# A change to a kernel

A Trainium2 kernel in Tile. Each change is traced through the code before it is run; then its result is given, and at the end why.

## The inputs

From the reference program:

~~~python
D_MODEL = 2048
BATCH = 1
SEQ = 256
DEPTH = 1
HEAD_DIM = 128
N_HEADS_SB = 8
N_HEADS_DSA = 8
N_IDX_HEADS = 16
IDX_DIM = 64
TOPK_MAX = 256
D_FF = 5632
CONV_WIDTH = 3
N_BUCKETS = 32
MAX_DISTANCE = 128
Q_BLOCK = 128
EPS = 1e-6
W_SB = N_HEADS_SB * HEAD_DIM
W_DSA = N_HEADS_DSA * HEAD_DIM
IN_SIZES = (W_SB, W_SB, W_SB, W_DSA, W_DSA, W_DSA,
            N_IDX_HEADS * IDX_DIM, IDX_DIM, N_IDX_HEADS, D_MODEL, D_MODEL)
P_IN = 3 * W_SB + 3 * W_DSA + N_IDX_HEADS * IDX_DIM + IDX_DIM + N_IDX_HEADS + 2 * D_MODEL
N_MIXERS = 3
GLA_HEADS = 4
GLA_DK = D_MODEL // 2
GLA_DV = D_MODEL
GLA_HK = GLA_DK // GLA_HEADS
GLA_HV = GLA_DV // GLA_HEADS
GLA_RANK = 16
GLA_TAU = 16.0
GLA_CHUNK = 64
GLA_IN = 2 * GLA_DK + 2 * GLA_DV + GLA_RANK
POOL_WINDOWS = (2, 4, 8, 16)
POOL_GROUPS = 4
POOL_GW = D_MODEL // POOL_GROUPS
DIFF_HEADS = 8
DIFF_HD = D_MODEL // DIFF_HEADS // 2
DIFF_VD = 2 * DIFF_HD
REL_BUCKETS = 32
REL_MAX_DIST = 128
N_GLA = (DEPTH + 2) // N_MIXERS
def setup_inputs(seed=0):
    out = dict(first_inputs(seed))
    for name, value in second_inputs(seed + 1).items():
        if name != "x":
            out[name + "_2"] = value
    return out
def setup_inputs(seed=0):
    import zlib
    import numpy as np
    out = dict(_drawn_inputs(seed))
    spreads = {}
    factors = {'b_ada': 3.927, 'conv_b': 8.0, 'gla_b_a_2': 3.24, 'gla_g_norm_2': 6.832}
    for name, (base, spread) in spreads.items():
        noise = np.random.default_rng([zlib.crc32(name.encode()), seed]).standard_normal(out[name].shape)
        drawn = base * np.exp(spread * noise) if base else spread * noise
        out[name] = __import__('jax').numpy.asarray(drawn.astype(out[name].dtype))
    for name, factor in factors.items():
        out[name] = (out[name] * factor).astype(out[name].dtype)
    return out
~~~

## The kernel

This version passes the check below.

~~~python
from collections import deque
from contextlib import ExitStack
import numpy as np
import concourse.bass as bass
import concourse.tile as tile
from concourse import mybir
from concourse._compat import with_exitstack
F32 = mybir.dt.float32
F32R = mybir.dt.float32r
I32 = mybir.dt.int32
AF = mybir.ActivationFunctionType
ALU = mybir.AluOpType
P = 128
S = 256
D = 2048
KD = D // P
FF = 5632
KF = FF // P
NH = 8
NIX = 16
TOPK = 64
EPS = 1e-6
NEG = -1e30
QSCALE = 128.0 ** -0.5
N_SLOTS = 65
LEVELS = (128, 64, 32, 16, 8, 4, 2, 1)
class Core:
    def __init__(self, ctx, tc, ap):
        self.tc, self.nc, self.ap = tc, tc.nc, ap
        self.wp = ctx.enter_context(tc.tile_pool(name="wp", bufs=3))
        self.cp = ctx.enter_context(tc.tile_pool(name="cp", bufs=1))
        self.sp = ctx.enter_context(tc.tile_pool(name="sp", bufs=3))
        self.ar = ctx.enter_context(tc.tile_pool(name="ar", bufs=1))
        self.dp = ctx.enter_context(tc.tile_pool(name="dp", bufs=1, space=bass.MemoryType.DRAM))
        self.ps = ctx.enter_context(tc.tile_pool(name="ps", bufs=4, space=bass.MemoryType.PSUM))
        self.slots = deque(range(N_SLOTS))
        self.held = {}
        self.bg = deque()
        self.modq = deque()
        self.colq = deque()
        self.rate = self.credit = 0.0
        self.mark = None
        self.dso, self.sbo = [None] * NH, [None] * NH
    def alloc(self, dt=F32):
        i = self.slots.popleft()
        t = self.ar.tile([P, 512], dt, name=f"slot{i}", tag=f"slot{i}", bufs=1)
        self.held[id(t)] = (i, t)
        return t
    def big(self, dt=F32):
        return self.ar.tile([P, 2048], dt, name="big", tag="big", bufs=1)
    def free(self, *ts):
        for t in ts:
            self.slots.append(self.held.pop(id(t))[0])
    def scr(self, n):
        if n <= S:
            return self.sp.tile([P, S], F32, name="t1", tag="t1", bufs=6)
        return self.sp.tile([P, 512], F32, name="t2", tag="t2", bufs=4)[:, :n]
    def acc(self):
        return self.ps.tile([P, 2, S], F32, name="acc", tag="acc", bufs=4)
    def misc(self):
        return self.ps.tile([P, 512], F32, name="misc", tag="misc", bufs=4)
    def pump(self, n=1):
        for _ in range(n):
            if self.bg:
                self.bg.popleft()()
    def drain(self):
        while self.bg:
            self.bg.popleft()()
    def raw(self):
        return self.wp.tile([P, 1024], F32, name="raw", tag="raw", bufs=4)
    def weights(self, src, n):
        nc = self.nc
        with self.tc.high_priority(offset=120):
            raw = self.raw()
            nc.sync.dma_start(raw[:, :n], src)
            hi = self.wp.tile([P, 1024], F32R, name="hi", tag="hi", bufs=4)
            lo = self.wp.tile([P, 1024], F32R, name="lo", tag="lo", bufs=4)
            self.mark = nc.scalar.copy(hi[:, :n], raw[:, :n])
            nc.vector.tensor_sub(lo[:, :n], raw[:, :n], hi[:, :n])
        self.credit += self.rate
        if self.credit >= 1.0:
            self.credit -= 1.0
            self.mod_step()
        return hi, lo
    def tile_mm(self, acc, hi, lo, x, j, first, last):
        def wide(start, stop):
            self.nc.tensor.matmul(acc, hi, x, start=start, stop=stop, skip_group_check=True)
        def narrow(stop):
            self.nc.tensor.matmul(acc[:, 1], lo, x[:, 0], start=False, stop=stop, skip_group_check=True)
        if j % 4 < 2 or first:
            wide(first, False)
            narrow(last)
        else:
            narrow(False)
            wide(False, last)
    def dense_b(self, src, kt, hs, evac, pump=0):
        acc = self.acc()
        k = 0
        while k < kt:
            kn = min(8, kt - k)
            hi, lo = self.weights(src[:, k * P:(k + kn) * P], kn * P)
            for j in range(kn):
                w = slice(j * P, (j + 1) * P)
                self.tile_mm(acc, hi[:, w], lo[:, w], hs[k + j], j, k + j == 0, k + j == kt - 1)
            k += kn
            self.pump(pump)
        evac(acc)
    def mm3(self, out, hi, lo, x, first, last):
        nc = self.nc
        mm = dict(skip_group_check=True)
        nc.tensor.matmul(out, hi, x[:, 0], start=first, stop=False, **mm)
        nc.tensor.matmul(out, hi, x[:, 1], start=False, stop=False, **mm)
        nc.tensor.matmul(out, lo, x[:, 0], start=False, stop=last, **mm)
    def dense_3(self, src, kt, hs, evac, pump=0):
        acc = self.acc()[:, 0]
        for k in range(0, kt, 8):
            hi, lo = self.weights(src[:, k * P:(k + 8) * P], 1024)
            for j in range(8):
                w = slice(j * P, (j + 1) * P)
                self.mm3(acc, hi[:, w], lo[:, w], hs[k + j], k + j == 0, k + j == kt - 1)
            self.pump(pump)
        evac(acc)
    def dense_wide(self, src, kt, hs, evacs, pump=0):
        nc = self.nc
        nn = len(evacs)
        kn = 8 // nn
        accs = [self.acc() for _ in evacs]
        for k0 in range(0, kt, kn):
            hi, lo = self.weights(src[:, k0 * nn * P:(k0 + kn) * nn * P], 1024)
            for j in range(8):
                k, acc = k0 + j // nn, accs[j % nn]
                w = slice(j * P, (j + 1) * P)
                self.tile_mm(acc, hi[:, w], lo[:, w], hs[k], j, k == 0, k == kt - 1)
            self.pump(pump)
        for acc, evac in zip(accs, evacs):
            evac(acc)
    def dense_a(self, src, hs, evac, pump=0):
        nc = self.nc
        a2 = (self.acc(), self.acc())
        for kp in range(KD // 2):
            hi, lo = self.weights(src[:, kp * 1024:(kp + 1) * 1024], 1024)
            for j in range(2):
                k = 2 * kp + j
                w = slice(j * 512, (j + 1) * 512)
                for t in range(2):
                    tt = slice(t * P, (t + 1) * P)
                    o = a2[t].rearrange("p a b -> p (a b)")
                    nc.tensor.matmul(o, hs[k][:, 0, tt], hi[:, w], start=(k == 0), stop=False)
                    nc.tensor.matmul(o, hs[k][:, 0, tt], lo[:, w], start=False, stop=False)
                    nc.tensor.matmul(o, hs[k][:, 1, tt], hi[:, w], start=False, stop=(k == KD - 1))
            if kp % 2:
                self.pump(pump)
        for t in range(2):
            evac(t, a2[t].rearrange("p a b -> p (a b)"))
    def evac_sum(self, out, acc, r=None, scale=1.0):
        nc = self.nc
        t = self.scr(256)
        nc.scalar.copy(t, acc[:, 1])
        nc.vector.tensor_add(out, acc[:, 0], t)
        if r is not None:
            nc.vector.scalar_tensor_tensor(out, out, scale, r, op0=ALU.mult, op1=ALU.mult)
    def put_split(self, dst, src):
        nc = self.nc
        nc.scalar.copy(dst[:, :S], src)
        nc.vector.tensor_sub(dst[:, S:], src, dst[:, :S])
    @staticmethod
    def hl(slot):
        return slot.rearrange("p (a b) -> p a b", a=2)
    def mod_fetch(self, offset=120):
        if not self.modq:
            return
        ci, j = self.modq.popleft()
        with self.tc.high_priority(offset=offset):
            col = self.wp.tile([P, D], F32, name="col", tag="col", bufs=2)
            self.nc.sync.dma_start(col, self.ap["w_ada"][ci * KD + j])
        self.colq.append((ci, j, col))
    def mod_reduce(self):
        ci, j, col = self.colq.popleft()
        n = ci * KD + j
        self.nc.vector.tensor_tensor_reduce(out=col, in0=col, in1=self.c_act, scale=1.0,
                                            scalar=self.vec["b_ada"][:, n:n + 1], op0=ALU.mult, op1=ALU.add,
                                            accum_out=self.mod[ci][:, j:j + 1])
        return ci, j
    def mod_step(self):
        self.mod_fetch()
        if self.colq and (len(self.colq) > 1 or not self.modq):
            self.mod_reduce()
    def stat_begin(self, two=False):
        self.st = self.alloc()
        self.st_two, self.st_n = two, 0
    def stat_add(self, x, k, g=None):
        nc = self.nc
        w = 512 if self.st_two else S
        self.sq = dst = self.st if self.st_n == 0 else self.scr(w)
        nc.scalar.activation(dst[:, :S], x, AF.Square)
        if self.st_two:
            nc.scalar.activation(dst[:, S:], x, AF.Square, scale=g[:, k:k + 1])
        if 0 < self.st_n < KD - 1:
            nc.vector.tensor_add(self.st[:, :w], self.st[:, :w], dst[:, :w])
        self.st_n += 1
        if self.st_n == KD - 2 and self.mark is not None:
            with self.tc.issue_after(self.mark.ins):
                nc.scalar.activation(self.warm, self.eps, AF.Sqrt)
    def rstd(self, out, ms, dim):
        nc = self.nc
        nc.scalar.activation(out, ms, AF.Sqrt, bias=self.eps, scale=1.0 / dim)
        nc.vector.reciprocal(out, out)
    def spread(self, out, col):
        nc = self.nc
        m = self.misc()
        dg = self.scr(256)
        for t in range(2):
            c = slice(t * P, (t + 1) * P)
            nc.vector.tensor_scalar_mul(dg[:, c], self.ident, col[:, t:t + 1])
        nc.tensor.matmul(m[:, :S], self.ones, dg, start=True, stop=True)
        nc.scalar.copy(out, m[:, :S])
    def keep_warm(self, n):
        m = self.misc()
        for _ in range(n):
            self.nc.tensor.matmul(m[:, :P], self.ones, self.ones, start=True, stop=True)
    def token_sums(self, out, parts):
        for i, st in enumerate(parts):
            self.nc.tensor.matmul(out, self.ones, st, start=(i == 0), stop=(i == len(parts) - 1))
    def stat_end(self):
        nc = self.nc
        m = self.misc()
        self.rs = self.alloc()
        r1, r2 = self.rs[:, :S], self.rs[:, S:]
        if not self.st_two:
            self.token_sums(m[:, :S], (self.st[:, :S], self.sq[:, :S]))
            self.keep_warm(20)
            self.free(self.st)
            self.rstd(r1, m[:, :S], D)
            return r1
        for i, st in enumerate((self.st, self.sq)):
            for q in range(4):
                nc.tensor.matmul(m[:, q:q + 1], st[:, q * P:(q + 1) * P], self.ones[:, 0:1],
                                 start=(i == 0 and q == 0), stop=(i == 1 and q == 3), skip_group_check=True)
        self.free(self.st)
        self.rt = self.sp.tile([P, 4], F32, name="rt", tag="rt", bufs=2)
        rt = self.rt
        self.rstd(rt[:, :2], m[:, :2], D)
        nc.vector.tensor_mul(rt[:, 2:4], rt[:, :2], rt[:, :2])
        nc.vector.tensor_mul(rt[:, 2:4], rt[:, 2:4], m[:, 2:4])
        self.rstd(rt[:, 2:4], rt[:, 2:4], D)
        nc.vector.tensor_mul(rt[:, 2:4], rt[:, 2:4], rt[:, :2])
        self.spread(r2, rt[:, 2:4])
        self.spread(r1, rt[:, :2])
        return r1, r2
    def h_mod(self, x, k, rstd, g, sh):
        nc = self.nc
        u = self.scr(256)
        gc, sc = g[:, k:k + 1], sh[:, k:k + 1]
        nc.vector.scalar_tensor_tensor(u, x, gc, rstd, op0=ALU.mult, op1=ALU.mult)
        s = self.alloc(F32R)
        nc.scalar.activation(s[:, :S], u, AF.Identity, bias=sc)
        nc.vector.scalar_tensor_tensor(s[:, S:], u, sc, s[:, :S], op0=ALU.add, op1=ALU.subtract)
        return s
    def h_scaled(self, x, gc):
        nc = self.nc
        s = self.alloc(F32R)
        nc.scalar.activation(s[:, :S], x, AF.Copy, scale=gc)
        nc.vector.scalar_tensor_tensor(s[:, S:], x, gc, s[:, :S], op0=ALU.mult, op1=ALU.subtract)
        return s
    def setup(self):
        nc, ap = self.nc, self.ap
        self.ones = self.cp.tile([P, P], F32, name="ones")
        nc.vector.memset(self.ones, 1.0)
        self.eps = self.cp.tile([P, 1], F32, name="eps")
        nc.vector.memset(self.eps, EPS)
        self.warm = self.cp.tile([P, 1], F32, name="warm")
        self.mod = [self.cp.tile([P, KD], F32, name=f"mod{i}") for i in range(6)]
        self.c_act = self.big()
        nc.scalar.preload_act_table_set("silu_and_others")
        with self.tc.high_priority(offset=2000):
            nc.sync.dma_start(self.c_act[0:1, :], ap["c"])
        self.vec = {}
        off = 0
        self.vt = self.cp.tile([P, sum(w for _, w in VECS)], F32, name="vecs")
        for n, w in VECS:
            self.vec[n] = self.vt[:, off:off + w]
            off += w
    def load_consts(self):
        nc, ap = self.nc, self.ap
        cst = self.cp.tile([P, 512], F32, name="cst")
        nc.sync.dma_start(cst, ap["cst"])
        self.ident, self.tri, self.u2, self.ut = cst[:, :128], cst[:, 128:256], cst[:, 256:512], cst[:, 256:384]
    def rel_bias(self):
        nc, ap = self.nc, self.ap
        oh = self.alloc()
        nc.sync.dma_start(oh[:32, :383], ap["onehot"])
        rb = self.cp.tile([32, NH], F32, name="rb")
        nc.sync.dma_start(rb, ap["rel_bias"])
        RP = P // NH
        g = self.dp.tile([P, NH, 383], F32, name="skew")
        rows_of = g.rearrange("p c q -> (p c q)")
        self.bias = [self.alloc() for _ in range(4)]
        def rows():
            rep = self.scr(256)[:, :P]
            nc.vector.tensor_copy(rep[:32, :].rearrange("p (h r) -> p h r", h=NH),
                                  rb.unsqueeze(2).broadcast_to([32, NH, RP]))
            m = self.misc()
            nc.tensor.matmul(m[:, :383], rep[:32, :], oh[:32, :383], start=True, stop=True)
            e = self.scr(384)
            nc.scalar.copy(e[:, :383], m[:, :383])
            nc.sync.dma_start(g, e[:, :383].unsqueeze(1).broadcast_to([P, NH, 383]))
            self.free(oh)
        def head(h):
            at = h * P * 383 + 127
            src = rows_of[at:at + P * 382].rearrange("(p q) -> p q", q=382)[:, :S]
            nc.sync.dma_start(self.bias[h // 2][:, (h % 2) * S:(h % 2 + 1) * S], src)
        return [rows] + [lambda h=h: head(h) for h in range(NH)]
    def ix_prepare(self, kw, qix):
        nc = self.nc
        self.qix, self.kw = qix, kw
        self.kdup = self.alloc()
        nc.sync.dma_start(self.kdup[64:128, :S], kw[0:64, :S])
        m = self.misc()
        self.wix = self.cp.tile([P, 2, NIX], F32, name="wix")
        for t in range(2):
            nc.tensor.transpose(m[:, t * P:(t + 1) * P], kw[:, t * P:(t + 1) * P], self.ident)
        nc.scalar.mul(self.wix, m[:, :256].rearrange("p (a b) -> p a b", a=2)[:, :, 64:64 + NIX], NIX ** -0.5)
        self.score = self.alloc()
    def ix_head(self, h):
        nc = self.nc
        lo = (h % 2) * 64
        pr = slice(lo, lo + 64)
        q = self.qix[h // 4][pr, ((h // 2) % 2) * S:((h // 2) % 2 + 1) * S]
        k = self.kdup[pr, :S] if lo else self.kw[pr, :S]
        m = self.misc()
        nc.tensor.matmul(m[:, :256], q[:, P:], k, start=True, stop=True)
        nc.tensor.matmul(m[:, 256:384], q[:, :P], k[:, :P], start=True, stop=True)
        r = self.scr(384)
        nc.scalar.activation(r, m[:, :384], AF.Relu, scale=64 ** -0.5)
        for t, c in ((1, slice(0, 256)), (0, slice(256, 384))):
            w = self.wix[:, t, h:h + 1]
            if h == 0:
                nc.vector.tensor_scalar_mul(self.score[:, c], r[:, c], w)
            else:
                nc.vector.scalar_tensor_tensor(self.score[:, c], r[:, c], w, self.score[:, c], op0=ALU.mult,
                                               op1=ALU.add)
    def ix_fill(self):
        self.nc.vector.tensor_add(self.score[:, :384], self.score[:, :384], self.cneg[:, :384])
        self.free(*self.qix, self.kw, self.kdup)
    def ix_round(self, i):
        nc = self.nc
        for c in (slice(0, 256), slice(256, 384)):
            m8 = self.sp.tile([P, 8], F32, name="m8", tag="m8", bufs=4)
            nc.vector.max(m8, self.score[:, c])
            nc.vector.match_replace(self.score[:, c], m8, self.score[:, c], -3e38)
    def ix_select(self):
        nc = self.nc
        nc.vector.tensor_scalar(self.score[:, :384], self.score[:, :384], -2e38, NEG, op0=ALU.is_gt, op1=ALU.mult)
        nc.vector.tensor_add(self.score[:, :384], self.score[:, :384], self.cneg[:, :384])
        self.free(self.cneg)
    def ds_head(self, h):
        nc = self.nc
        qk = self.dsqk[h]
        q, k = qk[:, :S], qk[:, S:]
        st = {}
        def logits():
            m = self.misc()
            nc.tensor.matmul(m[:, :256], q[:, P:], k, start=True, stop=True)
            nc.tensor.matmul(m[:, 256:384], q[:, :P], k[:, :P], start=True, stop=True)
            b = self.bias[h // 2][:, (h % 2) * S:(h % 2 + 1) * S]
            comb = self.scr(384)
            nc.vector.tensor_add(comb[:, :256], b, self.score[:, :256])
            nc.vector.tensor_add(comb[:, 256:], b[:, P:], self.score[:, 256:384])
            mx = self.sp.tile([P, 4], F32, name="mx", tag="mx", bufs=4)
            lg = self.scr(384)
            for i, c in enumerate((slice(0, 256), slice(256, 384))):
                nc.vector.tensor_tensor_reduce(out=lg[:, c], in0=m[:, c], in1=comb[:, c], scale=1.0, scalar=-3e38,
                                               op0=ALU.add, op1=ALU.max, accum_out=mx[:, i:i + 1])
            nc.vector.tensor_scalar_mul(mx[:, 0:2], mx[:, 0:2], -1.0)
            for i, c in enumerate((slice(0, 256), slice(256, 384))):
                nc.scalar.activation(lg[:, c], lg[:, c], AF.Exp, bias=mx[:, i:i + 1], accum_out=mx[:, 2 + i:3 + i])
            nc.vector.reciprocal(mx[:, 2:4], mx[:, 2:4])
            for i, c in enumerate((slice(0, 256), slice(256, 384))):
                nc.scalar.activation(lg[:, c], lg[:, c], AF.Copy, scale=mx[:, 2 + i:3 + i])
            st["p"] = lg
        def apply():
            lg = st["p"]
            m = self.misc()
            nc.tensor.transpose(m[:, 0:128], lg[:, 256:384], self.ident)
            nc.tensor.transpose(m[:, 128:256], lg[:, 0:128], self.ident)
            nc.tensor.transpose(m[:, 256:384], lg[:, 128:256], self.ident)
            pt = self.scr(384)
            nc.scalar.copy(pt, m[:, :384])
            o = self.misc()
            c = slice((h % 4) * P, (h % 4 + 1) * P)
            nc.tensor.matmul(o[:, :256], self.dsv[h // 4][0][:, c], pt[:, :256], start=True, stop=False,
                             skip_group_check=True)
            nc.tensor.matmul(o[:, 128:256], self.dsv[h // 4][1][:, c], pt[:, 256:384], start=False, stop=True,
                             skip_group_check=True)
            self.free(qk)
            self.dso[h] = self.alloc(F32R)
            self.put_split(self.dso[h], o[:, :S])
        return [logits, apply]
    def sb_group(self, heads):
        nc = self.nc
        st = {}
        def scores(h):
            q, k = self.sbqk[h][:, :S], self.sbqk[h][:, S:]
            m = self.misc()
            nc.tensor.matmul(m[:, :256], k[:, :P], q, start=True, stop=False, skip_group_check=True)
            nc.tensor.matmul(m[:, 256:384], k[:, P:], q[:, P:], start=False, stop=False, skip_group_check=True)
            e = self.scr(384)
            nc.scalar.activation(e, m[:, :384], AF.Abs)
            nc.scalar.activation(e, e, AF.Exp, scale=-1.0)
            st[h] = [m, e]
        def keep(h):
            m, e = st[h]
            nc.scalar.activation(e, e, AF.Ln, bias=1.0)
            nc.vector.scalar_tensor_tensor(e, m[:, :384], 0.0, e, op0=ALU.max, op1=ALU.add)
            nc.vector.tensor_mul(e, e, self.sbm[:, :384])
        def total(h):
            m, e = st[h]
            mm = dict(start=False, skip_group_check=True)
            nc.tensor.matmul(m[:, :256], self.tri, e[:, :256], stop=False, **mm)
            nc.tensor.matmul(m[:, 128:256], self.ones, e[:, 256:384], stop=False, **mm)
            nc.tensor.matmul(m[:, 256:384], self.tri, e[:, 256:384], stop=True, **mm)
            nc.vector.tensor_add(e, m[:, :384], self.sbneg[:, :384])
            nc.scalar.activation(e, e, AF.Exp)
        def apply(h):
            m, e = st[h]
            o = self.misc()
            c = slice((h % 4) * P, (h % 4 + 1) * P)
            nc.tensor.matmul(o[:, :256], self.sbv[h // 4][0][:, c], e[:, :256], start=True, stop=False,
                             skip_group_check=True)
            nc.tensor.matmul(o[:, 128:256], self.sbv[h // 4][1][:, c], e[:, 256:384], start=False, stop=True,
                             skip_group_check=True)
            self.free(self.sbqk[h])
            self.sbo[h] = self.alloc(F32R)
            self.put_split(self.sbo[h], o[:, :S])
        return [lambda f=f, h=h: f(h) for f in (scores, keep, total, apply) for h in heads]
    def mixer(self):
        nc, ap = self.nc, self.ap
        self.setup()
        xs = [self.alloc() for _ in range(KD // 2)]
        xv = [xs[k // 2][:, (k % 2) * S:(k % 2 + 1) * S] for k in range(KD)]
        sh1, g1 = self.mod[0], self.mod[1]
        self.modq.extend((ci, k) for k in range(KD) for ci in (1, 0))
        with self.tc.high_priority(offset=2000):
            for k in range(KD // 2):
                nc.sync.dma_start(xs[k], ap["x"][k])
            self.mod_fetch(0)
            nc.sync.dma_start(self.vt, ap["vecs"])
            self.mod_fetch(0)
        sq = [self.alloc() for _ in xs]
        for j, x in enumerate(xs):
            nc.scalar.activation(sq[j], x, AF.Square)
            if j:
                nc.vector.tensor_add(sq[0], sq[0], sq[j])
            if j % 2 == 0:
                c = slice(j * 256, j * 256 + 512)
                m = self.misc()
                nc.tensor.matmul(m, self.ones[0:1, :], self.c_act[0:1, c], start=True, stop=True)
                nc.scalar.activation(self.c_act[:, c], m, AF.Silu)
        m = self.misc()
        self.token_sums(m[:, :S], (sq[0][:, :S], sq[0][:, S:]))
        self.keep_warm(12)
        self.free(*sq)
        self.rs = self.alloc()
        r = self.rs[:, :S]
        kw = self.alloc()
        qix = [self.alloc() for _ in range(4)]
        self.dsqk = [self.alloc() for _ in range(NH)]
        self.sbqk = [self.alloc() for _ in range(NH)]
        dst = [(kw[:, :S], 1.0)] + [(qix[j // 2][:, (j % 2) * S:(j % 2 + 1) * S], 1.0) for j in range(8)]
        for qk in (self.dsqk, self.sbqk):
            for h in range(NH):
                dst += [(qk[h][:, :S], QSCALE), (qk[h][:, S:], 1.0)]
        gates = [self.alloc() for _ in range(7)]
        dst += [(g[:, S:], 1.0) for g in gates]
        hss, hs = [], []
        def column():
            ci, k = self.mod_reduce()
            if ci:
                nc.vector.scalar_tensor_tensor(g1[:, k:k + 1], g1[:, k:k + 1], 1.0, self.vec["g_mix"][:, k:k + 1],
                                               op0=ALU.add, op1=ALU.mult)
                return
            hss.append(self.h_mod(xv[k], k, r, g1, sh1))
            hs.append(self.hl(hss[-1]))
        def batch(b, k0, k1):
            banks = [self.acc().rearrange("p a b -> p (a b)") for _ in range(4)] + [self.misc() for _ in range(4)]
            for k in range(k0, k1):
                while len(hss) <= k:
                    column()
                for half in range(2):
                    hi, lo = self.weights(ap["w_in_k"][b, k, :, half * 1024:(half + 1) * 1024], 1024)
                    for j in range(8):
                        n = half * 8 + j
                        w = slice(j * P, (j + 1) * P)
                        self.mm3(banks[n // 2][:, (n % 2) * S:(n % 2 + 1) * S], hi[:, w], lo[:, w], hs[k],
                                 k == k0 and n % 2 == 0, k == k1 - 1)
                    for _ in range((0, 2)[half] if b == k == 0 else 1 if k == 0 else half):
                        while len(self.colq) > 1:
                            column()
                        if len(hss) < KD:
                            self.mod_fetch()
            for n in range(KD):
                o, sc = dst[b * KD + n]
                a = banks[n // 2][:, (n % 2) * S:(n % 2 + 1) * S]
                if k0 == 0:
                    nc.scalar.mul(o, a, sc)
                else:
                    nc.vector.scalar_tensor_tensor(o, a, sc, o, op0=ALU.mult, op1=ALU.add)
        column()
        self.rstd(r, m[:, :S], D)
        for k0, k1 in ((0, 2), (2, 7)):
            for b in range(3):
                batch(b, k0, k1)
        batch(0, 7, KD)
        with self.tc.issue_after(self.mark.ins):
            nc.scalar.preload_act_table_set("natural_log_exp_and_others")
        self.load_consts()
        self.rate = 0.25
        self.modq.extend((ci, j) for ci in (2, 4, 3, 5) for j in range(KD))
        batch(1, 7, KD)
        batch(2, 7, KD)
        self.free(self.rs, *xs)
        n_b = [0]
        def nxt():
            n_b[0] += 1
            return ap["w_in_b"][n_b[0] - 1]
        def to(o, sc=1.0):
            return lambda a: nc.scalar.mul(o, a, sc)
        self.cneg = self.alloc()
        nc.sync.dma_start(self.cneg[:, :384], ap["masks"][0])
        self.bg.append(lambda: self.ix_prepare(kw, qix))
        self.bg.extend([lambda h=h: self.ix_head(h) for h in range(NIX)])
        self.bg.append(self.ix_fill)
        self.bg.extend([lambda i=i: self.ix_round(i) for i in range(TOPK // 8)])
        self.bg.append(self.ix_select)
        self.bg.extend(self.rel_bias())
        def values(i0, pump):
            out = []
            for g in range(2):
                v = [self.alloc(), self.alloc()]
                self.dense_a(ap["w_in_a"][i0 + g], hs, lambda t, a: nc.scalar.copy(v[t], a), pump)
                out.append(v)
            return out
        self.rate = 0.2
        self.dsv = values(0, 2)
        parts = [self.ds_head(h) for h in range(NH)]
        self.bg.extend((parts[0][0], parts[1][0], lambda: None, lambda: None, parts[0][1]))
        for h in range(1, NH):
            if h + 1 < NH:
                self.bg.append(parts[h + 1][0])
            self.bg.append(parts[h][1])
        self.sbm, self.sbneg = self.alloc(), self.alloc()
        nc.sync.dma_start(self.sbm[:, :384], ap["masks"][1])
        nc.sync.dma_start(self.sbneg[:, :384], ap["masks"][2])
        self.sbv = values(2, 2)
        for g in range(4):
            self.bg.extend(self.sb_group((2 * g, 2 * g + 1)))
        gates += [self.alloc() for _ in range(9)]
        for n in range(7, 2 * KD):
            o = gates[n % KD][:, S:] if n < KD else gates[n % KD][:, :S]
            self.rate = 0.15 if n < 14 else 0.38
            self.dense_b(nxt(), KD, hs, lambda a: self.evac_sum(o, a), 2 if n >= 28 else 1)
        self.rate = 0.33
        self.drain()
        for v in self.dsv + self.sbv:
            self.free(*v)
        self.free(self.score, *self.bias, self.sbm, self.sbneg, *hss)
        osb = [self.hl(s) for s in self.sbo]
        ods = [self.hl(s) for s in self.dso]
        for n in range(KD):
            g = gates[n][:, S:]
            def gated(a):
                with self.tc.issue_after(self.mark.ins):
                    nc.scalar.activation(g, g, AF.Tanh, scale=0.5)
                self.evac_sum(u, a)
                nc.vector.scalar_tensor_tensor(g, g, 1.0, u, op0=ALU.add, op1=ALU.mult)
            u = self.scr(256)
            self.dense_b(ap["w_o_dsa"][n], NH, ods, gated)
        self.rate = 0.25
        ms = []
        for n in range(KD):
            g, g2 = gates[n][:, :S], gates[n][:, S:]
            def merge(a):
                with self.tc.issue_after(self.mark.ins):
                    nc.scalar.activation(g, g, AF.Tanh, scale=0.5)
                self.evac_sum(u, a)
                nc.vector.scalar_tensor_tensor(g, g, 1.0, u, op0=ALU.add, op1=ALU.mult)
                nc.vector.tensor_add(g, g, g2)
                ms.append(self.h_scaled(g, 0.5))
            u = self.scr(256)
            self.dense_b(ap["w_o_sb"][n], NH, osb, merge)
            self.free(gates[n])
        self.free(*self.sbo, *self.dso)
        xs = [self.alloc() for _ in range(KD // 2)]
        xv = [xs[k // 2][:, (k % 2) * S:(k % 2 + 1) * S] for k in range(KD)]
        for k in range(KD // 2):
            nc.sync.dma_start(xs[k], ap["x"][k])
        self.stat_begin()
        mh = [self.hl(s) for s in ms]
        for n in range(KD):
            if n == 0:
                def first(i, a):
                    self.residual(xv, i, a, self.mod[2])
                    self.stat_add(xv[i], i)
                self.dense_wide(ap["w_out_k"], KD, mh, [lambda a, i=i: first(i, a) for i in range(2)])
            if n < 2:
                continue
            if n < KD - 1:
                self.dense_b(ap["w_out"][n - 2], KD, mh, lambda a: self.residual(xv, n, a, self.mod[2]))
                self.stat_add(xv[n], n)
                continue
            def last(a):
                with self.tc.high_priority(offset=600):
                    nc.vector.scalar_tensor_tensor(xv[n], a, self.mod[2][:, n:n + 1], xv[n], op0=ALU.mult,
                                                   op1=ALU.add)
                    self.stat_add(xv[n], n)
            self.dense_3(ap["w_out"][n - 2], KD, mh, last)
        self.free(*ms)
        return xs, xv
    def residual(self, xv, n, acc, g=None):
        nc = self.nc
        t = self.scr(256)
        if g is None:
            nc.scalar.copy(t, acc[:, 1])
            nc.vector.tensor_add(xv[n], xv[n], acc[:, 0])
        else:
            gc = g[:, n:n + 1]
            nc.scalar.activation(t, acc[:, 1], AF.Copy, scale=gc)
            nc.vector.scalar_tensor_tensor(xv[n], acc[:, 0], gc, xv[n], op0=ALU.mult, op1=ALU.add)
        nc.vector.tensor_add(xv[n], xv[n], t)
    def hidden(self, j):
        if j < KF - 4:
            return self.alloc(F32R)
        i = j - (KF - 4)
        if i == 0:
            self.tail = self.big(F32R)
        return self.tail[:, i * 512:(i + 1) * 512]
    def ffn(self, xs, xv):
        nc, ap = self.nc, self.ap
        while len(self.modq) >= KD:
            self.mod_step()
        self.rate = KD / (4.0 * (KF - 6))
        sh2, g2, gt2 = self.mod[3], self.mod[4], self.mod[5]
        nc.vector.scalar_tensor_tensor(g2, g2, 1.0, self.vec["g_ffn"], op0=ALU.add, op1=ALU.mult)
        r = self.stat_end()
        hss = [self.h_mod(xv[k], k, r, g2, sh2) for k in range(KD)]
        self.free(self.rs)
        hs = [self.hl(s) for s in hss]
        cw, cb = self.vec["conv_w"], self.vec["conv_b"]
        hid = []
        def unit(j):
            t = self.scr(512)
            a, y = t[:, :S], t[:, S:]
            def gate(acc):
                self.evac_sum(a, acc)
                nc.vector.tensor_scalar(y, a, cw[:, 2 * KF + j:2 * KF + j + 1], cb[:, j:j + 1], op0=ALU.mult,
                                        op1=ALU.add)
                for d in (1, 2):
                    w = cw[:, (2 - d) * KF + j:(2 - d) * KF + j + 1]
                    nc.vector.scalar_tensor_tensor(y[:, d:], a[:, :S - d], w, y[:, d:], op0=ALU.mult, op1=ALU.add)
                nc.scalar.activation(y, y, AF.Silu)
            def up(acc):
                self.evac_sum(a, acc)
                nc.vector.tensor_mul(a, a, y)
                s = self.hidden(j)
                self.put_split(s, a)
                hid.append(s)
            return [gate, up]
        self.dense_wide(ap["w_gu1_k"], KD, hs, unit(0) + unit(1))
        for j in range(2, KF):
            for i, ev in enumerate(unit(j)):
                self.dense_b(ap["w_gu1"][2 * (j - 2) + i], KD, hs, ev)
        self.free(*hss)
        hh = [self.hl(s) for s in hid]
        gf, gn = self.vec["g_final"], self.vec["norm_g"]
        g3 = self.cp.tile([P, KD], F32, name="g3")
        nc.vector.tensor_mul(g3, gf, gn[:, :KD])
        self.stat_begin(two=True)
        self.hss = []
        for n in range(KD):
            self.dense_b(ap["w_down"][n], KF, hh, lambda a: self.residual(xv, n, a, gt2))
            self.hss.append(self.h_scaled(xv[n], g3[:, n:n + 1]))
            self.stat_add(xv[n], n, gf)
        self.free(*hid[:KF - 4])
    def gla(self, xs, xv):
        nc, ap = self.nc, self.ap
        r1, r = self.stat_end()
        gf = self.vec["g_final"]
        rt = self.rt
        hss = self.hss
        hs = [self.hl(s) for s in hss]
        wb = ap["gla_b"]
        alr = self.alloc()
        def alr_out(a):
            self.evac_sum(alr[:, :S], a, r)
            nc.vector.memset(alr[32:33, :S], 1.0)
            for k in range(KD):
                nc.vector.scalar_tensor_tensor(xv[k], xv[k], gf[:, k:k + 1], r1, op0=ALU.mult, op1=ALU.mult)
        self.dense_b(wb[0], KD, hs, alr_out)
        wa2 = [self.alloc(), self.alloc()]
        for i in range(2):
            nc.sync.dma_start(wa2[i][:33], ap["gla_a2"][:, i * 512:(i + 1) * 512])
        la = [[self.alloc(), self.alloc()] for _ in range(2)]
        bt = [self.alloc() for _ in range(4)]
        qs = [self.alloc() for _ in range(4)]
        ks = [self.alloc() for _ in range(4)]
        hold = []
        def decay_abs(i, t):
            m = self.misc()
            nc.tensor.matmul(m, alr[:33, t * P:(t + 1) * P], wa2[i][:33], start=True, stop=True)
            e = la[i][t]
            nc.scalar.activation(e, m, AF.Abs)
            nc.scalar.activation(e, e, AF.Exp, scale=-1.0)
            hold.append((m, e))
        def decay_log():
            for m, e in hold:
                nc.scalar.activation(e, e, AF.Ln, bias=1.0)
                nc.vector.scalar_tensor_tensor(e, m, 0.0, e, op0=ALU.min, op1=ALU.subtract)
            self.free(alr, *wa2)
        def cums(h):
            m = self.misc()
            for d in range(2):
                o = m[:, d * S:(d + 1) * S]
                i, c = h // 2, slice((h % 2) * 256 + d * P, (h % 2) * 256 + (d + 1) * P)
                nc.tensor.matmul(o, la[i][0][:, c], self.u2, start=(d == 0), stop=False, skip_group_check=True)
                nc.tensor.matmul(o[:, P:], la[i][1][:, c], self.ut, start=False, stop=(d == 1),
                                 skip_group_check=True)
            nc.scalar.mul(bt[h], m, 1.0 / 16.0)
        self.bg.extend([lambda i=i, t=t: decay_abs(i, t) for i in range(2) for t in range(2)])
        self.bg.append(decay_log)
        self.bg.extend([lambda h=h: cums(h) for h in range(4)])
        gm = self.cp.tile([P, 7 * 64], I32, name="gm")
        nc.sync.dma_start(gm, ap["gla_masks"])
        kts = [self.alloc() for _ in range(4)]
        for s in kts:
            nc.vector.memset(s, 0.0)
        att = [self.alloc() for _ in range(4)]
        cnt = [0]
        def diag(h):
            m = self.misc()
            for i in range(2):
                for d in range(2):
                    c = slice(d * S + i * P, d * S + (i + 1) * P)
                    nc.tensor.matmul(m[:, i * P:(i + 1) * P], ks[h][:, c], qs[h][:, c],
                                     start=(i == 0 and d == 0), stop=(i == 1 and d == 1), skip_group_check=True)
            for i in range(2):
                nc.vector.tensor_mul(att[h][:, 2 * i * P:(2 * i + 1) * P], m[:, i * P:(i + 1) * P], self.ident)
        def level(h, li):
            sz = LEVELS[li]
            nb = 512 // (2 * sz)
            def vw(s):
                return s.rearrange("p (n two m) -> p n two m", two=2, m=sz)
            b4, q4, k4 = vw(bt[h]), vw(qs[h]), vw(ks[h])
            kt = kts[cnt[0] % 4]
            cnt[0] += 1
            ref = b4[:, :, 0, sz - 1:sz].broadcast_to([P, nb, sz])
            dq, dk = self.scr(256), self.scr(256)
            dq3, dk3 = (x.rearrange("p (n m) -> p n m", m=sz) for x in (dq, dk))
            nc.vector.tensor_sub(dq3, b4[:, :, 1, :], ref)
            nc.vector.tensor_sub(dk3, ref, b4[:, :, 0, :])
            nc.scalar.activation(dq, dq, AF.Exp)
            nc.scalar.activation(dk, dk, AF.Exp)
            nc.vector.tensor_mul(dq3, dq3, q4[:, :, 1, :])
            nc.vector.tensor_mul(vw(kt)[:, :, 0, :], dk3, k4[:, :, 0, :])
            m = self.misc()
            if sz == 128:
                for d in range(2):
                    nc.tensor.matmul(m[:, :P], kt[:, d * S:d * S + P], dq[:, d * P:(d + 1) * P], start=(d == 0),
                                     stop=(d == 1))
                nc.scalar.copy(att[h][:, P:2 * P], m[:, :P])
                return
            for i in range(2):
                for d in range(2):
                    nc.tensor.matmul(m[:, i * 64:(i + 1) * 64], kt[:, d * S + i * P:d * S + (i + 1) * P],
                                     dq[:, d * P + i * 64:d * P + (i + 1) * 64], start=(i == 0 and d == 0),
                                     stop=(i == 1 and d == 1), skip_group_check=True)
            mk = gm[:, (li - 1) * 64:li * 64].rearrange("p (n m) -> p n m", m=sz)
            for i in range(2):
                o = att[h][:, 2 * i * P:(2 * i + 1) * P].rearrange("p (n two m) -> p n two m", two=2, m=sz)[:, :, 1, :]
                nc.vector.copy_predicated(o, mk, m[:, i * 64:(i + 1) * 64].rearrange("p (n m) -> p n m", m=sz))
        for h in range(4):
            for d in range(2):
                c = slice(d * S, (d + 1) * S)
                self.dense_b(wb[1 + 4 * h + d], KD, hs, lambda a: self.evac_sum(qs[h][:, c], a, r, 1.0 / 16.0), 1)
            for d in range(2):
                c = slice(d * S, (d + 1) * S)
                self.dense_b(wb[3 + 4 * h + d], KD, hs, lambda a: self.evac_sum(ks[h][:, c], a, r), 1)
            if h == 0:
                self.drain()
                self.free(*la[0], *la[1])
            self.bg.append(lambda h=h: diag(h))
            self.bg.extend([lambda h=h, li=li: level(h, li) for li in range(len(LEVELS))])
        vs = []
        for g in range(4):
            v = [self.alloc(), self.alloc()]
            self.dense_a(ap["gla_v"][g], hs,
                         lambda t, a: nc.scalar.activation(v[t], a, AF.Copy, scale=rt[:, 2 + t:3 + t]), 1)
            vs.append(v)
        self.drain()
        self.free(*qs, *ks, *bt, *kts)
        gno = self.cp.tile([P, 4], F32, name="gno")
        nc.vector.tensor_scalar_mul(gno, self.vec["gla_g"], 0.5)
        on = [self.alloc() for _ in range(8)]
        def out_head(h):
            ms = [self.misc(), self.misc()]
            sq = [self.scr(512), self.scr(512)]
            for v in range(4):
                o = ms[v // 2][:, (v % 2) * S:(v % 2 + 1) * S]
                c = slice(v * P, (v + 1) * P)
                nc.tensor.matmul(o, vs[h][0][:, c], att[h][:, :256], start=(v % 2 == 0), stop=False,
                                 skip_group_check=True)
                nc.tensor.matmul(o[:, P:], vs[h][1][:, c], att[h][:, 256:384], start=False, stop=(v % 2 == 1),
                                 skip_group_check=True)
            for i in range(2):
                nc.scalar.activation(sq[i], ms[i], AF.Square)
            nc.vector.tensor_add(sq[0], sq[0], sq[1])
            nc.vector.tensor_add(sq[0][:, :S], sq[0][:, :S], sq[0][:, S:])
            m = self.misc()
            for t in range(2):
                nc.tensor.matmul(m[:, t:t + 1], sq[0][:, t * P:(t + 1) * P], self.ones[:, 0:1], start=(t == 0),
                                 stop=(t == 1), skip_group_check=True)
            ro = self.sp.tile([P, 2], F32, name="ro", tag="ro", bufs=2)
            self.rstd(ro, m[:, :2], 512)
            rs = self.scr(256)
            self.spread(rs, ro)
            for v in range(4):
                o = ms[v // 2][:, (v % 2) * S:(v % 2 + 1) * S]
                n = 4 * h + v
                nc.vector.scalar_tensor_tensor(on[n // 2][:, (n % 2) * S:(n % 2 + 1) * S], o, gno[:, v:v + 1], rs,
                                               op0=ALU.mult, op1=ALU.mult)
        self.bg.extend([lambda h=h: out_head(h) for h in range(4)])
        oss = []
        def silu(u, a):
            t = self.scr(256)
            self.evac_sum(u, a, r)
            nc.scalar.activation(t, u, AF.Tanh, scale=0.5)
            nc.vector.scalar_tensor_tensor(u, t, 1.0, u, op0=ALU.add, op1=ALU.mult)
        def gated(n, u):
            nc.vector.tensor_mul(u, u, on[n // 2][:, (n % 2) * S:(n % 2 + 1) * S])
            s = self.alloc(F32R)
            self.put_split(s, u)
            oss.append(s)
        def both(n, a):
            u = self.scr(256)
            silu(u, a)
            gated(n, u)
        early = [self.alloc(), self.alloc()]
        ev = [early[n // 2][:, (n % 2) * S:(n % 2 + 1) * S] for n in range(4)]
        for n in range(4):
            self.dense_b(wb[17 + n], KD, hs, lambda a: silu(ev[n], a), 1)
        self.drain()
        for n in range(4):
            gated(n, ev[n])
        self.free(*early)
        for n in range(4, KD):
            self.dense_b(wb[17 + n], KD, hs, lambda a: both(n, a))
        self.free(*on, *att, *hss, self.rs)
        for v in vs:
            self.free(*v)
        oh = [self.hl(s) for s in oss]
        self.stat_begin()
        self.hss = []
        gn = self.vec["norm_g"]
        for n in range(KD):
            self.dense_b(ap["gla_w_out"][n], KD, oh, lambda a: self.residual(xv, n, a))
            self.hss.append(self.h_scaled(xv[n], gn[:, KD + n:KD + n + 1]))
            self.stat_add(xv[n], n)
        self.free(*oss)
    def swiglu(self, xs, xv):
        nc, ap = self.nc, self.ap
        r = self.stat_end()
        hss = self.hss
        hs = [self.hl(s) for s in hss]
        hid = []
        for j in range(KF):
            a_ = self.scr(512)
            a, y = a_[:, :S], a_[:, S:]
            def gate(acc):
                self.evac_sum(y, acc, r)
                nc.scalar.activation(y, y, AF.Silu)
                nc.vector.tensor_mul(y, y, r)
            self.dense_b(ap["w_gu"][2 * j], KD, hs, gate)
            def up(acc):
                self.evac_sum(a, acc)
                nc.vector.tensor_mul(a, a, y)
                s = self.hidden(j)
                self.put_split(s, a)
                hid.append(s)
            self.dense_b(ap["w_gu"][2 * j + 1], KD, hs, up)
        self.free(*hss, self.rs)
        hh = [self.hl(s) for s in hid]
        for n in range(KD):
            def out(a):
                self.residual(xv, n, a)
                nc.sync.dma_start(ap["out"][n], xv[n])
            self.dense_b(ap["w_dn"][n], KF, hh, out)
        self.free(*hid[:KF - 4])
VECS = [("b_ada", 6 * KD), ("g_mix", KD), ("g_ffn", KD), ("g_final", KD), ("norm_g", 2 * KD), ("conv_w", 3 * KF),
        ("conv_b", KF), ("gla_g", 4)]
@with_exitstack
def tile_blocks(ctx: ExitStack, tc: tile.TileContext, ap):
    core = Core(ctx, tc, ap)
    xs, xv = core.mixer()
    core.ffn(xs, xv)
    core.gla(xs, xv)
    core.swiglu(xs, xv)
def _btiles(w):
    k, n = w.shape
    return np.ascontiguousarray(w.reshape(k // P, P, n // P, P).transpose(2, 1, 0, 3)).reshape(n // P, P, k)
def _wide(w):
    k, n = w.shape
    return np.ascontiguousarray(w.reshape(k // P, P, n).transpose(1, 0, 2)).reshape(P, -1)
def _atiles(w):
    k, n = w.shape
    return np.ascontiguousarray(w.reshape(k // P, P, n // 512, 512).transpose(2, 1, 0, 3)).reshape(n // 512, P, -1)
def _cols(v):
    v = np.asarray(v, np.float32).reshape(-1)
    return v.reshape(-1, P).T
def _bucket(n):
    n = np.maximum(n, 0)
    nf = np.maximum(n, 1).astype(np.float32)
    large = 16 + (np.log(nf / np.float32(16)) / np.float32(np.log(8.0)) * np.float32(16)).astype(np.int32)
    return np.where(n < 16, n, np.minimum(large, 31))
def _constants():
    i = np.arange(P)
    f = np.float32
    eye = np.eye(P, dtype=f)
    tri = (i[:, None] >= i[None, :]).astype(f)
    upper = (i[:, None] <= i[None, :]).astype(f)
    ones = np.ones((P, P), f)
    zero = np.zeros((P, P), f)
    cst = np.concatenate([eye, tri, upper, ones], 1)
    later = np.where(i[None, :] > i[:, None], f(NEG), f(0))
    strict = (i[:, None] < i[None, :]).astype(f)
    masks = np.stack([
        np.concatenate([zero, later, later], 1),
        np.concatenate([-strict, -ones, -strict], 1),
        np.concatenate([np.where(strict > 0, f(0), f(NEG)), zero, np.where(strict > 0, f(0), f(NEG))], 1),
    ]).astype(f)
    onehot = (_bucket(255 - np.arange(383))[None, :] == np.arange(32)[:, None]).astype(f)
    gm = []
    for m in LEVELS[1:]:
        c = np.arange(64) // m
        gm.append(((i[:, None] // (2 * m) == c[None, :]) & ((i[:, None] // m) % 2 == 0)).astype(np.int32))
    return cst, masks, onehot, np.ascontiguousarray(np.concatenate(gm, 1))
def _layout(q):
    f = {k: np.asarray(v) for k, v in q.items()}
    w = f["w_in"][0]
    cut = np.cumsum([0, 1024, 1024, 1024, 1024, 1024, 1024, 1024, 64, 16, 2048, 2048])
    q_sb, k_sb, v_sb, q_ds, k_ds, v_ds, q_ix, k_ix, w_ix, g_sb, g_ds = (w[:, a:b] for a, b in zip(cut[:-1], cut[1:]))
    pad = np.zeros((D, 48), np.float32)
    def pairs(a, b):
        return np.stack([a.reshape(D, -1, P), b.reshape(D, -1, P)], 2).reshape(D, -1)
    def heads(a, b, m):
        return np.stack([a.reshape(D, -1, m), b.reshape(D, -1, m)], 2).reshape(D, -1)
    cst, masks, onehot, gm = _constants()
    wi = np.concatenate([k_ix, w_ix, pad, q_ix, pairs(q_ds, k_ds), pairs(q_sb, k_sb), g_ds, g_sb], 1)
    gu1 = pairs(f["w_gate"][0], f["w_up"][0])
    vecs = {"b_ada": f["b_ada"][0], "g_mix": f["g_mix"][0], "g_ffn": f["g_ffn"][0], "g_final": f["g_final"],
            "norm_g": f["norm_g_2"][0], "conv_w": f["conv_w"][0], "conv_b": f["conv_b"][0],
            "gla_g": f["gla_g_norm_2"][0]}
    gw = f["gla_w_in_2"][0]
    gq, gk, gv, gr, ga = gw[:, :1024], gw[:, 1024:2048], gw[:, 2048:4096], gw[:, 4096:6144], gw[:, 6144:]
    a2 = np.zeros((33, 1024), np.float32)
    a2[:16], a2[32] = f["gla_w_a2_2"][0], f["gla_b_a_2"][0]
    gu = f["ffn_w_gu_2"][0]
    return {
        "x": np.ascontiguousarray(f["x"][0].T).reshape(KD // 2, 2, P, S).transpose(0, 2, 1, 3).reshape(KD // 2, P, 2 * S),
        "c": f["c"],
        "cst": cst, "masks": masks, "onehot": onehot, "gla_masks": gm,
        "rel_bias": f["rel_bias"],
        "vecs": np.ascontiguousarray(np.concatenate([_cols(vecs[n]) for n, _ in VECS], 1)),
        "w_ada": np.ascontiguousarray(f["w_ada"][0].T).reshape(96, P, D),
        "w_in_k": np.ascontiguousarray(wi[:, :6144].reshape(KD, P, 3, 2048).transpose(2, 0, 1, 3)),
        "w_in_b": _btiles(wi[:, 6144:]),
        "w_in_a": _atiles(np.concatenate([v_ds, v_sb], 1)),
        "w_o_sb": _btiles(f["w_o_sb"][0]), "w_o_dsa": _btiles(f["w_o_dsa"][0]), "w_out_k": _wide(f["w_out"][0][:, :256]),
        "w_out": _btiles(f["w_out"][0][:, 256:]),
        "w_gu1_k": _wide(gu1[:, :512]),
        "w_gu1": _btiles(gu1[:, 512:]), "w_down": _btiles(f["w_down"][0]),
        "gla_b": _btiles(np.concatenate([ga, np.zeros((D, 112), np.float32), heads(gq, gk, 256), gr], 1)),
        "gla_v": _atiles(gv), "gla_a2": a2, "gla_w_out": _btiles(f["gla_w_out_2"][0]),
        "w_gu": _btiles(pairs(gu[:, :FF], gu[:, FF:])), "w_dn": _btiles(f["ffn_w_down_2"][0]),
    }
def kernel(**inputs):
    import concourse.bacc as bacc
    from concourse.bass_utils import run_bass_kernel_spmd
    lay = _layout(inputs)
    nc = bacc.Bacc("TRN2", target_bir_lowering=False, num_devices=1, dynamic_dma_scratch_size=1024)
    arrays, ap = {}, {}
    for n, a in lay.items():
        a = np.ascontiguousarray(a)
        arrays["in_" + n] = a
        ap[n] = nc.dram_tensor("in_" + n, a.shape, mybir.dt.from_np(a.dtype), kind="ExternalInput").ap()
    ap["out"] = nc.dram_tensor("out_y", (KD, P, S), F32, kind="ExternalOutput").ap()
    with tile.TileContext(nc) as tc:
        tile_blocks(tc, ap)
    r = run_bass_kernel_spmd(nc, [arrays], core_ids=[0])
    y = np.asarray(r.results[0]["out_y"]).reshape(D, S)
    return np.ascontiguousarray(y.T).reshape(1, S, D)
~~~

## The check

Each version is built for the chip and then run in the instruction-level simulator with its race detector on. The run must end, and the outputs must be finite and agree with the reference within bounds. A version can fail by a data race, a semaphore race, a deadlock, NaN or inf, wrong values, a read of memory that it has not written, or a refusal by the build. The simulator fills memory that was never written with NaN and refuses most reads of bytes that still belong to an earlier tile. Tile gives a tile its slot at its first write; tiles of one tag take their slots in the order in which the code first writes them, while other ready work may be reordered; a deadlock over slots is found when the kernel is built.

## Change 1, to the kernel above

~~~diff
--- before.py
+++ after.py
@@ -396,6 +396,9 @@
             self.dso[h] = self.alloc(F32R)
             self.put_split(self.dso[h], o[:, :S])
         return [logits, apply]
+    @staticmethod
+    def blocks(t):
+        return t.rearrange("p (a b) -> p a b", a=2)[:, :, :P]
     def sb_group(self, heads):
         nc = self.nc
         st = {}
@@ -404,23 +407,28 @@
             m = self.misc()
             nc.tensor.matmul(m[:, :256], k[:, :P], q, start=True, stop=False, skip_group_check=True)
             nc.tensor.matmul(m[:, 256:384], k[:, P:], q[:, P:], start=False, stop=False, skip_group_check=True)
-            e = self.scr(384)
+            f = self.scr(512)
+            e = f[:, :384]
             nc.scalar.activation(e, m[:, :384], AF.Abs)
             nc.scalar.activation(e, e, AF.Exp, scale=-1.0)
-            st[h] = [m, e]
+            st[h] = [m, f]
         def keep(h):
-            m, e = st[h]
+            m, f = st[h]
+            e = f[:, :384]
             nc.scalar.activation(e, e, AF.Ln, bias=1.0)
             nc.vector.scalar_tensor_tensor(e, m[:, :384], 0.0, e, op0=ALU.max, op1=ALU.add)
-            nc.vector.tensor_mul(e, e, self.sbm[:, :384])
+            b = self.blocks(f)
+            nc.vector.tensor_mul(b, b, self.blocks(self.sbm))
         def total(h):
             m, e = st[h]
             mm = dict(start=False, skip_group_check=True)
             nc.tensor.matmul(m[:, :256], self.tri, e[:, :256], stop=False, **mm)
             nc.tensor.matmul(m[:, 128:256], self.ones, e[:, 256:384], stop=False, **mm)
             nc.tensor.matmul(m[:, 256:384], self.tri, e[:, 256:384], stop=True, **mm)
-            nc.vector.tensor_add(e, m[:, :384], self.sbneg[:, :384])
-            nc.scalar.activation(e, e, AF.Exp)
+            nc.scalar.activation(e[:, P:2 * P], m[:, P:2 * P], AF.Exp)
+            b = self.blocks(e)
+            nc.vector.tensor_add(b, self.blocks(m), self.blocks(self.sbneg))
+            nc.scalar.activation(b, b, AF.Exp)
         def apply(h):
             m, e = st[h]
             o = self.misc()
@@ -530,9 +538,11 @@
         self.bg.append(lambda: self.ix_prepare(kw, qix))
         self.bg.extend([lambda h=h: self.ix_head(h) for h in range(NIX)])
         self.bg.append(self.ix_fill)
+        bias = self.rel_bias()
+        self.bg.append(bias[0])
         self.bg.extend([lambda i=i: self.ix_round(i) for i in range(TOPK // 8)])
         self.bg.append(self.ix_select)
-        self.bg.extend(self.rel_bias())
+        self.bg.extend(bias[1:])
         def values(i0, pump):
             out = []
             for g in range(2):
@@ -557,9 +567,9 @@
         gates += [self.alloc() for _ in range(9)]
         for n in range(7, 2 * KD):
             o = gates[n % KD][:, S:] if n < KD else gates[n % KD][:, :S]
-            self.rate = 0.15 if n < 14 else 0.38
+            self.rate = 0.15 if n < 14 else 0.38 if n < 24 else 0.1
             self.dense_b(nxt(), KD, hs, lambda a: self.evac_sum(o, a), 2 if n >= 28 else 1)
-        self.rate = 0.33
+        self.rate = 0.5
         self.drain()
         for v in self.dsv + self.sbv:
             self.free(*v)
~~~

### Trace

1. The hunks in order.
 - New static method `blocks(t)`: views a 512-column tile as [P, 2, 256] and keeps the first 128 of each half, so columns 0:128 and 256:384.
 - `scores`: takes `f = self.scr(512)` (tag `t2`) in place of `scr(384)`, with `e = f[:, :384]`, and stores `f`.
 - `keep`: the mask multiply runs on `blocks(f)` and `blocks(self.sbm)` only.
 - `total`: the middle columns 128:256 go straight from PSUM `m` through Exp, while the outer blocks get the add of `sbneg` and then Exp.
 - `mixer`: `rel_bias()` is called before the `ix_round` entries, and its `rows` step moves ahead of them.
 - `mixer`: `self.rate` becomes 0.1 for n >= 24 and 0.5 at the drain.

2. Shapes of `blocks`. `f` is `t2[:, :512]`, `self.sbm` and `self.sbneg` are [P, 512] slots, and `m` is a [P, 512] misc tile of one 2 KiB bank. All split as 2 x 256. The result is [P, 2, 128] with unit inner step and partitions from dim 0. Each op has at most one PSUM input: `nc.vector.tensor_add(b, self.blocks(m), self.blocks(self.sbneg))` reads PSUM once. That is legal for VectorE as the Trainium skill's PSUM page states it.

3. Could `blocks` read unwritten bytes? `sbm` and `sbneg` are loaded by `nc.sync.dma_start(self.sbm[:, :384], ap["masks"][1])` and its sibling, which cover 0:384. `f` is written on 0:384 by the Abs activation. `m` is written on 0:256 and 256:384 by the score matmuls. The views never reach 384:512. Nothing unwritten is touched.

4. Tag `t2`. `scr(384)` and `scr(512)` both return a slice of the same [P, 512] tile with `bufs=4`. The slot size and the number of live tiles are unchanged: two heads of a group hold two `t2` tiles, as before.

5. `total`, middle block. Before, columns 128:256 got `m + sbneg`. `masks[2]` is `[where(strict, 0, NEG), zero, where(strict, 0, NEG)]`, so the middle term is zero. `nc.scalar.activation(e[:, P:2 * P], m[:, P:2 * P], AF.Exp)` is therefore equivalent to the old path. It writes `e` columns 128:256, which the `tri` matmul reads earlier; Tile tracks that write after read on `e`, and the ACT and DVE accesses to the bank of `m` are serialised by Tile's same-bank tracking.

6. `keep`, middle block. Is the middle of `masks[1]` also neutral? It is built as `np.concatenate([-strict, -ones, -strict], 1)`. The middle is `-ones`, not `+ones`. The old `nc.vector.tensor_mul(e, e, self.sbm[:, :384])` negated softplus in columns 128:256. The new `nc.vector.tensor_mul(b, b, self.blocks(self.sbm))` leaves those columns positive.

7. Does another line restore the sign? `keep` computes `Ln(1 + e)` and then `max(m, 0) + e`, which is +softplus. In `total`, `nc.tensor.matmul(m[:, :256], self.tri, e[:, :256], ...)` adds it with `tri` of plain 0/1 values, and `_constants` is not in the diff. Nothing negates the middle. The fault is reached in head 0, the first call of `keep`, and in every later head.

8. Size of the error. For key 0 and query 128 (column 128), `tri[k, 0] = (k >= 0)` sums all 128 rows: the exponent is logit + the sum of 128 softplus values. The added `self.ones` matmul over `e[:, 256:384]` contributes the masked second block. At query 128 `strict` has no key before it, so this term is 0.

 The correct exponent is logit minus that sum. The new one is logit plus it. Softplus(0) is 0.693, so 128 x 0.693 = 88.7 for zero logits. Convexity adds about variance/8 per element: with a logit standard deviation near 0.8 the sum is about 99. The fp32 Exp overflows just above 88.72.

9. Does that stay finite? `nc.scalar.activation(e[:, P:2 * P], m[:, P:2 * P], AF.Exp)` then gives +inf at key 0, query 128, and probably at several low keys and queries just past 128. `apply` multiplies that by `sbv`, giving inf or NaN in `o`. `put_split` computes `src - dst`, where inf - inf is NaN. The value passes through `w_o_sb` and then the merge into everything after it.

 The exact logit spread rests on the drawn weights, which are not printed. A head whose logits are mostly negative could stay under the limit, but all eight heads and several (key, query) pairs near the corner would have to do so.

10. Order of the bias work. `rows` now runs after `ix_fill`, and the heads still follow `ix_select`. The heads read `skew` in DRAM, which `rows` writes earlier in program order, and Tile tracks that dependence. `self.bias` is allocated at the `rel_bias()` call, still before `ds_head`. `self.free(oh)` only comes earlier, so the slot count cannot get tighter. The `misc` and `scr` tiles of `rows` are short-lived. This closes.

11. Rates. Steps before `w_out` count roughly: 36 weight tiles x 0.25 = 9, 32 x 0.2 = 6.4, 14 x 0.15 = 2.1, 20 x 0.38 = 7.6, 16 x 0.1 = 1.6, 16 x 0.5 = 8 and 16 x 0.25 = 4, about 38.7. `mod[2]` needs the first 16 columns plus one fetch, which is met. The `w_out` phase has 4 + 26 + 2 = 32 tiles x 0.25 = 8, giving about 46.7 of 64. At the ffn, `while len(self.modq) >= KD: self.mod_step()` brings the fetches to 49 and the reductions to 48, which covers `ci` 2, 4 and 3. The remaining columns of `ci` 5 follow at the ffn rate as before. This does not fail.

12. Weighing. The build and the ordering hold. The one fault is certain on every schedule: the middle block of the stick-breaking log terms has lost its minus sign. It makes weights that should decay grow up to about exp(89) or more, so overflow to inf, then NaN through the hi/lo split, is the likely first symptom. Finite wrong values are the weaker alternative, if logits happen to lie low. The forecast is a failure by inf or NaN.

Verdict before the run: it produces NaN or inf (chance of passing: 2 in 100).

### Result

The version produced NaN or inf.

~~~text
NonfiniteError: dt.float32@misc_5121_set+128:[[512, 128], [1, 128]]_acted has 704 nonfinite elements, 4.296875%
~~~

## Trying a fix

Step 6 found this fault. `misc_5121` at `+128`, shape 128 by 128, is the middle block of `m` that `total` passes to Exp; 704 of its 16384 activated elements are nonfinite. `keep` must supply the minus sign on columns 128:256; the outer blocks keep their masks.

~~~diff
--- before.py
+++ after.py
@@ -420,4 +420,5 @@
             b = self.blocks(f)
             nc.vector.tensor_mul(b, b, self.blocks(self.sbm))
+            nc.vector.tensor_scalar_mul(e[:, P:2 * P], e[:, P:2 * P], -1.0)
         def total(h):
             m, e = st[h]
~~~

The added line gives columns 128:256 the factor -1 that the middle of `masks[1]` used to supply, so the exponents are again logit minus the softplus sums. Tile orders the in-place write between the add and the matmuls of `total`. No tile, slot or PSUM access is added. The middle of `masks[2]` is zero, so its omission needs no repair. The moved `rows` step and the new rates remain a small risk that the NaN could have hidden. Chance of passing: 94 in 100.

The patched version passed the check.

The pass confirms that the sign in columns 128:256 was the fault; the patched version was not run on a chip. The patch cures it and keeps the other hunks. It gives up the narrowing in `keep`: `blocks` covers 256 columns and the new multiply the other 128, so all 384 are still processed, by one more VectorE instruction per head. The moved `rows` step and the rates passed only together with the rest.

## Why change 1 failed

The deciding rule comes from the code: a block may be skipped only where its mask is neutral for the operation or where the mask's effect is supplied elsewhere. Before the change the multiply ran over all 384 columns, so the sign held in `-ones` reached the middle block together with the outer ones. Skipping `sbneg` there stays sound, because an add of zero is neutral. A chip would be harmed too (not run), since the wrong sign is in the arithmetic; ScalarE and VectorE compute in fp32 by the Trainium skill.

The trace in hindsight. Step 6 decided it, and steps 7 to 9 followed the lost sign to the very Exp that the message names. The rate sums 38.7 and 46.7 agree with the loops. Steps 8 and 9 rested on a guess about the spread of the logits, since the drawn weights are not printed; the nonfinite results settle that exponents do pass the limit. The patched version keeps the moved `rows` step and the new rates, so the closings of steps 10 and 11 stand in the simulator.

To carry over. When a change narrows a mask operation to some blocks, evaluate each skipped block of the mask constant: zero is neutral for an add, but only +1 is neutral for a multiply, and a block whose mask is not neutral cannot be skipped unless its effect, here the minus sign, is supplied elsewhere.
